# A change to a kernel

A Trainium2 kernel in raw Bass. Each change is traced through the code before it is run; then its result is given, and at the end why.

## The inputs

From the reference program:

~~~python
D_MODEL = 1024
BATCH = 1
SEQ = 1024
DEPTH = 1
DEC_BATCH = 1
DEC_SEQ = 256
PAST_LEN = 128
F32 = jnp.float32
HEAD_DIM = 64
MIX_WIDTH = D_MODEL
N_HEADS_A = MIX_WIDTH // (2 * HEAD_DIM)
WIDTH_A = N_HEADS_A * HEAD_DIM
N_HEADS_B = MIX_WIDTH // (2 * HEAD_DIM)
N_KV_B = N_HEADS_B // 4
WIDTH_B = N_HEADS_B * HEAD_DIM
KV_WIDTH_B = N_KV_B * HEAD_DIM
IN_COLS = 3 * WIDTH_A + WIDTH_B + 2 * KV_WIDTH_B
SPLITS = (WIDTH_A, 2 * WIDTH_A, 3 * WIDTH_A, 3 * WIDTH_A + WIDTH_B, 3 * WIDTH_A + WIDTH_B + KV_WIDTH_B)
DILATED_PATTERNS = ((128, 1), (512, 4), (2048, 16))
ROPE_THETA = 500000.0
ROPE_DIMS_A = HEAD_DIM // 4
AXIAL_THETA = 10000.0
GRID_W = 64
Q_BLOCK = 128
N_GROUPS = 4
EXPERTS_PER_GROUP = 8
N_EXPERTS = N_GROUPS * EXPERTS_PER_GROUP
TOP_K_IN_GROUP = 2
D_EXPERT = D_MODEL // 2
MOE_BLOCK = 128
EPS = 1e-6
NEG = -1e30
kernel_name = 'hybrid_dilated_axial_hmoe_encoder'
_drawn_inputs = setup_inputs
def setup_inputs(seed: int = 0) -> dict:
    key = jax.random.key(seed)
    ks = jax.random.split(key, 26)
    D = D_MODEL
    nrm = jax.random.normal
    return {
        'x_prompt': nrm(ks[0], (BATCH, SEQ, D), F32),
        'x_sample': nrm(ks[1], (DEC_BATCH, DEC_SEQ, D), F32),
        'c_prompt': nrm(ks[2], (BATCH, D), F32),
        'c_sample': nrm(ks[3], (DEC_BATCH, D), F32),
        'ln1_g': 1.0 + 0.05 * nrm(ks[4], (DEPTH, D), F32),
        'ln2_g': 1.0 + 0.05 * nrm(ks[5], (DEPTH, D), F32),
        'w_ada': 0.5 * D ** -0.5 * nrm(ks[6], (DEPTH, D, 6 * D), F32),
        'b_ada': 0.02 * nrm(ks[7], (DEPTH, 6 * D), F32),
        'w_in': D ** -0.5 * nrm(ks[8], (DEPTH, D, IN_COLS), F32),
        'w_out': MIX_WIDTH ** -0.5 * nrm(ks[9], (DEPTH, MIX_WIDTH, D), F32),
        'qn_g': 1.0 + 0.05 * nrm(ks[10], (DEPTH, HEAD_DIM), F32),
        'kn_g': 1.0 + 0.05 * nrm(ks[11], (DEPTH, HEAD_DIM), F32),
        'on_a_g': 1.0 + 0.05 * nrm(ks[12], (DEPTH, WIDTH_A), F32),
        'on_b_g': 1.0 + 0.05 * nrm(ks[13], (DEPTH, WIDTH_B), F32),
        'w_rg': D ** -0.5 * nrm(ks[14], (DEPTH, D, N_GROUPS), F32),
        'b_rg': 0.01 * nrm(ks[15], (DEPTH, N_GROUPS), F32),
        'w_re': D ** -0.5 * nrm(ks[16], (DEPTH, D, N_EXPERTS), F32),
        'b_re': 0.01 * nrm(ks[17], (DEPTH, N_EXPERTS), F32),
        'w1': D ** -0.5 * nrm(ks[18], (DEPTH, N_EXPERTS, D, D_EXPERT), F32),
        'w3': D ** -0.5 * nrm(ks[19], (DEPTH, N_EXPERTS, D, D_EXPERT), F32),
        'w2': D_EXPERT ** -0.5 * nrm(ks[20], (DEPTH, N_EXPERTS, D_EXPERT, D), F32),
        'lnf_g': 1.0 + 0.05 * nrm(ks[21], (D,), F32),
        'w_adaf': 0.5 * D ** -0.5 * nrm(ks[22], (D, 2 * D), F32),
        'b_adaf': 0.02 * nrm(ks[23], (2 * D,), F32),
    }
def setup_inputs(seed=0):
    import zlib
    import numpy as np
    out = dict(_drawn_inputs(seed))
    spreads = {}
    factors = {'ln1_g': 4.974,
     'ln2_g': 3.299,
     'qn_g': 8.0,
     'kn_g': 8.0,
     'on_a_g': 4.43,
     'on_b_g': 4.625,
     'b_rg': 37.895,
     'b_re': 8.0}
    for name, (base, spread) in spreads.items():
        noise = np.random.default_rng([zlib.crc32(name.encode()), seed]).standard_normal(out[name].shape)
        drawn = base * np.exp(spread * noise) if base else spread * noise
        out[name] = jnp.asarray(drawn.astype(out[name].dtype))
    for name, factor in factors.items():
        out[name] = (out[name] * factor).astype(out[name].dtype)
    return out
~~~

## The kernel

This version passes the check below. Parts that the changes do not touch are left out, as marked.

~~~python
from contextlib import ExitStack
import numpy as np
import concourse.bass as bass
from concourse import mybir
F32 = mybir.dt.float32
F32R = mybir.dt.float32r
BF16 = mybir.dt.bfloat16
I32 = mybir.dt.int32
ALU = mybir.AluOpType
ACT = mybir.ActivationFunctionType
AX = mybir.AxisListType
P = 128
D = 1024
KC = D // P
S0, S1 = 1024, 256
T = S0 + S1
NT = T // P
NT0 = S0 // P
HD = 64
NHA = NHB = 8
# ... lines 21 to 26 left out
HALF = 512
SCALE = HD ** -0.5
VW = HD + 1
BW = HD + 2
VA = NHA * VW
WIN = 256
NOV = (2 * T) // P - 1
NBLK = NE + NOV
NRAW, NEXTRA = 12, 8
BLOCKS = [(0, 512), (512, 1024), (1024, 1536), (1536, 2048), (2048, 2304)]
# ... lines 37 to 43 left out
        self.eng.wait_ge(self.sem, self.base + self.n)
    def enter(self, i, per):
        self.kept, self.per = self.base + self.n, per
        self.base, self.n = i * per + self.kept, 0
    def leave(self, times):
        assert self.n == self.per, (self.n, self.per)
        self.base, self.n = self.kept + times * self.per, 0
class Memory:
    def __init__(self, nc, ctx, prefix, retired):
        self.nc, self.ctx, self.prefix, self.owned, self.retired = nc, ctx, prefix, [], retired
        ctx.callback(self.release)
    def release(self):
        self.retired.extend(self.owned)
    def block(self):
        self.clear_retired()
        return self.ctx.enter_context(self.nc.Block())
    def clear_retired(self):
        if self.retired:
            self.nc.clear_and_free_semaphores(self.retired)
            self.retired.clear()
    def sb(self, name, shape, dt=F32):
        return self.ctx.enter_context(self.nc.sbuf_tensor(f"{self.prefix}_{name}", shape, dt))
    def ps(self, name, shape=(P, 512), dt=F32):
        return self.ctx.enter_context(self.nc.psum_tensor(f"{self.prefix}_{name}", list(shape), dt))
    def sem(self, name):
        self.owned.append(self.nc.alloc_semaphore(f"{self.prefix}_{name}"))
        return self.owned[-1]
    def sems(self, name, n):
        return [self.sem(f"{name}{i}") for i in range(n)]
def make_identity(nc, eng, ident, sem):
    eng.memset(ident[:], 0.0).then_inc(sem, 1)
# ... lines 75 to 77 left out
def stage_modulation(nc, retired, w_hi, w_lo, cT, first, x_all, c_all, w_ada, b_ada, ln1_g, w_in, rope_tab, qn_g, kn_g, mods):
# ... lines 79 to 83 left out
    with ExitStack() as ctx:
        m = Memory(nc, ctx, "mod", retired)
# ... lines 86 to 96 left out
        def split_low(eng, n, made):
            k, half = divmod(n, 2)
            cols = slice(half * WHALF, (half + 1) * WHALF)
# ... lines 100 to 137 left out
        def _(act):
            act.wait_ge(c_loaded, 16)
            act.activation(c_sb[:], c_sb[:], ACT.Silu).then_inc(silued, 1)
            for n in range(NWC):
# ... lines 142 to 144 left out
                act.copy(w_hi[:, k, half * WHALF:(half + 1) * WHALF], ring[:, i % NR, :]).then_inc(hi_ready, 1)
# ... lines 146 to 193 left out
def stage_projection(nc, retired, w_hi, w_lo, cT, first, x_all, mods, rope_tab, w_ada, b_ada, w_adaf, b_adaf, ln2_g, lnf_g, q_dram, k_dram, v_dram):
    CW, KS, NR = 256, 4, 2
    with ExitStack() as ctx:
        m = Memory(nc, ctx, "prj", retired)
# ... lines 198 to 208 left out
        tp = m.ps("tp", (P, D))
        pp = [m.ps(f"pp{n}") for n in range(4)]
        names = ("const_made", "ss_ready", "ms_ready", "rstd_ready", "h_mul", "h_ready", "tp_ready",
                 "hi_ready", "hT_ready", "reduced", "ms8_ready", "rs8_ready", "dve_own")
        (const_made, ss_ready, ms_ready, rstd_ready, h_mul, h_ready, tp_ready, hi_ready, hT_ready, reduced,
# ... lines 214 to 218 left out
        PLACE = (slice(0, 512), slice(512, 1024), None, slice(1024, 1536), slice(1536, 1792))
        vectors = [(w_ada, b_ada, v * D, {4: ln2_g}.get(v)) for v in range(2, 6)] + [(w_adaf, b_adaf, 0, None), (w_adaf, b_adaf, D, lnf_g)]
# ... lines 221 to 226 left out
        PLACES = [(t, n) for t in range(NT) for n in ((3, 4, 0, 1, 2) if t == LAST else (0, 1, 2, 3, 4))]
        PLACE_OF = {place: g for g, place in enumerate(PLACES)}
# ... lines 229 to 234 left out
        def tiles(eng, body):
            for t in range(NT):
                body(t, t % 2, t // 2, int(t + 1 >= NT0), t == LAST)
# ... lines 238 to 241 left out
        def _(sp):
# ... lines 243 to 254 left out
            def load_bias(i):
                v, part = PARTS[i]
                _, b, c0, norm = vectors[v]
                cols = slice(c0 + part * CW, c0 + (part + 1) * CW)
# ... lines 259 to 276 left out
            def body(t, b, u, s_next, last):
# ... lines 278 to 281 left out
                if peeled and t == NT0 - 2:
                    sp.wait_ge(h_ready, NT0)
                    first.load_mods(sp, mods, 1)
                for n in order(last):
# ... lines 286 to 303 left out
                    rows = values[:].rearrange("p h d -> p (h d)") if n == 2 else stage[:, PLACE[n]]
                    sp.dma_start(dst[bass.ts(t, P), c:c + w], rows).then_inc(stored[n], 16)
# ... lines 306 to 335 left out
        def _(act):
            def square(t, b, u):
                act.wait_ge(x_loaded[b], (u + 1) * 16)
                if not isinstance(t, int) or t:
                    act.wait_ge(tp_ready, t)
                act.activation(h[:], x[:, b, :], ACT.Square, scale=D ** -0.5, accum_out=ss[:, b:b + 1]).then_inc(ss_ready, 1)
            def split_hi(t, b):
                act.wait_ge(tp_ready, t + 1)
                act.copy(hT_hi[:, b].rearrange("p k t -> p (k t)")[:, 0:HALF], tp[:, 0:HALF])
                act.copy(hT_hi[:, b].rearrange("p k t -> p (k t)")[:, HALF:D], tp[:, HALF:D]).then_inc(hi_ready, 1)
            square(0, 0, 0)
            split_hi(0, 0)
            def body(t, b, u, s_next, last):
                if not last:
                    square(t + 1, 1 - b, u + b)
                for n in order(last):
                    lo, hi = BLOCKS[n]
                    act.wait_ge(proj_ready[n], t + 1)
                    act.wait_ge(stored[n], (t + 1) * (16 if n < 4 else 32))
                    if n == 2:
                        act.copy(values[:, :, 0:HD], pp[PLACE_OF[t, n] % 4][:].rearrange("p (h d) -> p h d", d=HD)).then_inc(copied[n], 1)
                    else:
                        act.copy(stage[:, PLACE[n]], pp[PLACE_OF[t, n] % 4][:, 0:hi - lo]).then_inc(copied[n], 1)
                    if n >= 3:
                        w = (512, 128)[n - 3]
                        act.wait_ge(staged[7 - n], t + 1)
                        act.activation(sq[:, 0:w], pp[PLACE_OF[t, n] % 4][:, 0:w], ACT.Square, scale=HD ** -0.5).then_inc(squared[n], 1)
# ... lines 363 to 369 left out
        def _(dve):
# ... lines 371 to 378 left out
            def split_lo(t, b):
                dve.wait_ge(hi_ready, t + 1)
                dve.tensor_tensor(hT_lo[:, b].rearrange("p k t -> p (k t)"), tp[:],
# ... lines 382 to 395 left out
            def norm_b(t, b, u, n, last):
# ... lines 397 to 414 left out
                for c in range(2):
                    step = dve.tensor_tensor(s5[:, :, :, c, :], v5[:, :, :, 1 - c, :],
                                             sin[:, :, c, :].unsqueeze(1).to_broadcast([P, H, 2, 16]), ALU.mult)
                own.did(step)
# ... lines 419 to 449 left out
        def _(pe):
            def transposes(t):
# ... lines 452 to 454 left out
                for k in range(KC):
                    mm = pe.transpose(tp[:, k * P:(k + 1) * P], h[:, k:D:KC], ident[:])
                mm.then_inc(tp_ready, 1)
# ... lines 458 to 472 left out
            def body(t, b, u, s_next, last):
                pe.wait_ge(hT_ready, t + 1)
                for n in order(last):
                    lo, hi = BLOCKS[n]
                    if PLACE_OF[t, n] >= 4:
                        t0, n0 = PLACES[PLACE_OF[t, n] - 4]
                        pe.wait_ge(bank_read[n0], t0 + 2)
                    for k in range(KC):
                        for a, w in ((hT_hi, w_hi), (hT_hi, w_lo), (hT_lo, w_hi)):
                            mm = pe.matmul(pp[PLACE_OF[t, n] % 4][:, 0:hi - lo], a[:, b, k, :], w[:, k, lo:hi],
# ... lines 483 to 508 left out
def stage_dilated(nc, retired, ahead, kT_b, kL_b, v2_b, parts_b, qT_b, ident_f, ident, fold, q_dram, k_dram, v_dram, count_tab, branches, y_dram):
    near_dram, far_dram = branches
    HP, STEPS = NHA // 2, NT0 + 1
    LAST = NHA * STEPS
    PAD = 64
    KW = PAD + S0 + PAD + S1
    SAMPLE = PAD + S0 + PAD
    NGR = STEPS
    with ExitStack() as ctx:
        m = Memory(nc, ctx, "dil", retired)
        flat = ahead.raw[:].rearrange("p s d -> p (s d)")
        sizes = (NT * 2 * P, NT * 2 * P, 7 * WIN, WIN, (NT0 + 1) * VA)
        q, k, counts, zeros, v_near = (flat[:, sum(sizes[:i]):sum(sizes[:i + 1])] for i in range(len(sizes)))
        q, k = (z.rearrange("p (t n) -> p t n", n=2 * P) for z in (q, k))
        counts, v_near = counts.rearrange("p (n w) -> p n w", w=WIN), v_near.rearrange("p (t h d) -> p t h d", h=NHA, d=VW)
        far_k, far_l = m.sb("far_k", [P, 2, 4, WIN], F32R), m.sb("far_l", [P, 2, 4, WIN], F32R)
        parts_k = m.sb("parts_k", [P, 2, NT, 4, HD], F32R)
        parts_q = m.sb("parts_q", [P, 2, NT, 2, HD], F32R)
        qT, kT, kL = m.sb("qT", [P, 2, T], F32R), m.sb("kT", [P, 2, KW], F32R), m.sb("kL", [P, 2, KW], F32R)
        v_far, v_sam = m.sb("v_far", [P, NT0, NHA, VW]), m.sb("v_sam", [P, 2, NHA, VW])
        s, prob, pT = m.sb("s", [P, 2, 2, WIN]), m.sb("prob", [P, 2, 2, WIN]), m.sb("pT", [P, 2, 4, P])
        ob = m.sb("ob", [P, 2, STEPS, 2, BW])
        warm = m.sb("warm", [P, 1])
        sc = [m.ps(f"sc{i}") for i in range(2)]
        tp = [m.ps(f"tp{i}") for i in range(2)]
        op = [m.ps(f"op{i}") for i in range(2)]
        gp = [m.ps(f"gp{i}") for i in range(2)]
        names = ("id_made", "id_ready", "zeros_made", "pads_made", "zeros_stored", "counts_loaded", "v_loaded", "kv_loaded",
                 "qb_loaded", "k_hi", "q_hi", "k_lo", "q_lo", "b_hi", "b_lo", "turned", "turn_kept", "scores_ready", "masked",
                 "exped", "tp_ready", "pT_kept", "pv_ready", "o_kept")
        (id_made, id_ready, zeros_made, pads_made, zeros_stored, counts_loaded, v_loaded, kv_loaded, qb_loaded, k_hi, q_hi,
         k_lo, q_lo, b_hi, b_lo, turned, turn_kept, scores_ready, masked, exped, tp_ready, pT_kept, pv_ready, o_kept
         ) = (m.sem(n) for n in names)
        q_loaded, k_loaded, stored = m.sems("q_loaded", HP), m.sems("k_loaded", HP), m.sems("stored", 2)
        block = m.block()
        def turns(i):
            return i // 3, 4 * (i % 3), min(4, NT - 4 * (i % 3))
        TURNS_B = [(0, "k", 0), (0, "k", 4), (0, "low", 0), (0, "low", 4), (0, "q", 0), (1, "k", 0), (1, "k", 4), (1, "low", 0),
                   (1, "low", 4), (None, "k", NT0), (None, "low", NT0)]
        def far_copy(h, i):
            what, t0, w = turns(i)
            dst = (far_k, far_l)[what][:, h % 2, :, t0 * P // 4:(t0 + w) * P // 4]
            return dst, gp[(NGR * h + i) % 2][:, 0:w * P].rearrange("p (m c) -> p c m", c=4)
        def turns_at(i):
            return range((3 * i + 1) // 2, (3 * i + 4) // 2) if i < 6 else ()
        def turns_b_at(i):
            return range(i, i + 1) if i < 7 else range(2 * i - 7, 2 * i - 5)
        @block.sync
        def _(sp):
            def load_heads(hp):
                cols, at = slice(hp * P, (hp + 1) * P), slice(hp % 2 * P, (hp % 2 + 1) * P)
                if hp >= 2:
                    sp.wait_ge(k_lo, 2 * hp - 2)
                    sp.wait_ge(q_lo, 2 * hp - 2)
                sp.dma_start(k[:, :, at], k_dram[:, cols].rearrange("(t p) n -> p t n", p=P)).then_inc(k_loaded[hp], 16)
                sp.dma_start(q[:, :, at], q_dram[:, cols].rearrange("(t p) n -> p t n", p=P)).then_inc(q_loaded[hp], 16)
            load_heads(0)
            sp.dma_start(counts.rearrange("p n w -> p (n w)"), count_tab).then_inc(counts_loaded, 16)
            va = v_dram[:, 0:VA]
            sp.wait_ge(pads_made, 5)
            sp.dma_start(v_near[64:P, 0].rearrange("p h d -> p (h d)"), va[0:64, :]).then_inc(v_loaded, 16)
            sp.dma_start(v_near[:, 1:NT0].rearrange("p t h d -> p t (h d)"), va[64:S0 - 64, :].rearrange("(t p) n -> p t n", p=P)
                         ).then_inc(v_loaded, 16)
            sp.dma_start(v_near[0:64, NT0].rearrange("p h d -> p (h d)"), va[S0 - 64:S0, :]).then_inc(v_loaded, 16)
# ... lines 573 to 575 left out
            sp.dma_start(v_sam[:].rearrange("p t h d -> p t (h d)"), va[S0:T, :].rearrange("(t p) n -> p t n", p=P)
                         ).then_inc(v_loaded, 16)
            load_heads(1)
            for h in range(NHA):
# ... lines 580 to 590 left out
                for g in range(2):
                    sp.wait_ge(o_kept, 3 * h + 2 + g)
                    sp.dma_start(far_dram[g * 512:(g + 1) * 512, h, :].rearrange("(p c) d -> p c d", c=4),
                                 ob[:, b, 4 * g:4 * g + 4, 1, :]).then_inc(stored[b], 16)
                sp.dma_start(near_dram[0:S0, h, :].rearrange("(t p) d -> p t d", p=P), ob[:, b, 0:NT0, 0, :]).then_inc(stored[b], 16)
                sp.dma_start(near_dram[S0:T, h, :].rearrange("(t p) d -> p t d", p=P), ob[:, b, NT0, :, :]).then_inc(stored[b], 16)
                if 1 <= h < NHA - 1:
# ... lines 598 to 600 left out
                    sp.dma_start(y_dram[first * P:end * P, :].rearrange("(p b) (r d) -> p (b r) d", p=P, d=WIN),
                                 zeros[:].unsqueeze(1).to_broadcast([P, (end - first) * D // WIN, WIN])).then_inc(zeros_stored, 16)
# ... lines 603 to 606 left out
        def _(pool):
            make_identity(nc, pool, ident_f, id_made)
            pool.memset(v_near[:, 0], 0.0).then_inc(pads_made, 1)
            pool.memset(v_near[:, NT0], 0.0).then_inc(pads_made, 1)
            pool.memset(zeros[:], 0.0).then_inc(zeros_made, 1)
            for h in range(NHA):
                cols = slice(h % 4 * HD, (h % 4 + 1) * HD)
# ... lines 614 to 628 left out
            for kv in range(NKVB):
                step = pool.tensor_tensor(v2_b[:, :, kv, 1, :], q[:, :, kv * HD:(kv + 1) * HD], v2_b[:, :, kv, 0, :].bitcast(F32),
                                          ALU.subtract)
            step.then_inc(b_lo, 1)
        @block.scalar
        def _(act):
            def split_hi(h):
                cols = slice(h % 4 * HD, (h % 4 + 1) * HD)
# ... lines 637 to 639 left out
                for c in range(2):
                    step = act.copy(parts_k[:, h % 2, :, c, :], k[:, :, cols])
                step.then_inc(k_hi, 1)
                act.wait_ge(q_loaded[h // 2], 16)
                act.copy(parts_q[:, h % 2, :, 0, :], q[:, :, cols]).then_inc(q_hi, 1)
            def split_hi_b(kv):
                act.wait_ge(kv_loaded, 32)
                act.wait_ge(turned, NGR * (NHA - 1 + kv))
                for c in range(2):
                    step = act.copy(parts_k[:, kv, :, c, :], k[:, :, kv * HD:(kv + 1) * HD])
                step.then_inc(b_hi, 1)
                if kv == 0:
                    act.wait_ge(qb_loaded, 16)
                    act.copy(parts_b[:, :, 0, :].rearrange("p (t a) d -> p t a d", a=2), q[:, 0:4, P:2 * P].rearrange("p t (a d) -> p t a d", d=HD)).then_inc(b_hi, 1)
                    return
                for i in range(NKVB):
                    step = act.copy(v2_b[:, :, i, 0, :], q[:, :, i * HD:(i + 1) * HD])
                step.then_inc(b_hi, 1)
            def keep_turned(h, i):
                n = NGR * h + i
                what, t0, w = turns(i)
                act.wait_ge(turned, n + 1)
                if i == 0 and h >= 2:
                    act.wait_ge(scores_ready, STEPS * (h - 1))
                if what == 2:
                    act.copy(qT[:, h % 2, t0 * P:(t0 + w) * P], gp[n % 2][:, 0:w * P]).then_inc(turn_kept, 1)
                    return
                c = SAMPLE if t0 == NT0 else PAD + t0 * P
                if t0 < NT0:
                    act.copy(*far_copy(h, i))
                if what == 0:
                    act.copy(kT[:, h % 2, c:c + w * P], gp[n % 2][:, 0:w * P]).then_inc(turn_kept, 1)
                else:
                    act.copy(kL[:, h % 2, c:c + w * P], gp[n % 2][:, 0:w * P]).then_inc(turn_kept, 1)
            def keep_turned_b(i):
                n = NGR * NHA + i
                kv, what, t0 = TURNS_B[i]
                act.wait_ge(turned, n + 1)
                if what == "q":
                    act.copy(qT_b[:].rearrange("p h t -> p (h t)"), gp[n % 2][:]).then_inc(turn_kept, 1)
                    return
                dst = kT_b if what == "k" else kL_b
                if kv is None:
                    act.copy(dst[:, :, S0:T], gp[n % 2][:].rearrange("p (k t) -> p k t", k=NKVB)).then_inc(turn_kept, 1)
                else:
                    act.copy(dst[:, kv, t0 * P:(t0 + 4) * P], gp[n % 2][:]).then_inc(turn_kept, 1)
            def exp(n):
                h, i = divmod(n, STEPS)
                act.wait_ge(masked, n + 1)
                if n >= 2:
                    act.wait_ge(tp_ready, n - 1)
                for x in range(2):
                    step = act.activation(prob[:, n % 2, x, :], s[:, n % 2, x, :], ACT.Exp, bias=ob[:, h % 2, i, x, HD + 1:BW], scale=-1.0)
                step.then_inc(exped, 1)
            act.wait_ge(zeros_made, 1)
            act.activation(warm[:], zeros[:, 0:1], ACT.Exp)
            split_hi(0)
            act.wait_ge(pads_made, 5)
            for i in range(NGR):
                keep_turned(0, i)
            split_hi(1)
            exp(0)
            for n in range(LAST):
                h, i = divmod(n, STEPS)
                if n + 1 < LAST:
                    exp(n + 1)
                if h + 1 < NHA:
                    for j in turns_at(i):
# ... lines 708 to 719 left out
        def _(dve):
            dve.wait_ge(id_made, 2)
            dve.tensor_copy(ident[:], ident_f[:]).then_inc(id_ready, 1)
            dve.tensor_tensor(fold[:], ident_f[:, 0:HD], ident_f[:, HD:P], ALU.add).then_inc(id_ready, 1)
            dve.memset(parts_k[:, :, :, 3, :].bitcast(F32), 0.0).then_inc(pads_made, 1)
            for z in (kT, kL):
                dve.memset(z[:, :, 0:PAD].bitcast(F32), 0.0)
                dve.memset(z[:, :, PAD + S0:SAMPLE].bitcast(F32), 0.0).then_inc(pads_made, 1)
            def mask(n):
                h, i = divmod(n, STEPS)
                if n == 0:
                    dve.wait_ge(counts_loaded, 16)
                if i == 0 and h >= 2:
                    dve.wait_ge(stored[h % 2], 64 * (h // 2))
                dve.wait_ge(scores_ready, n + 1)
                if n >= 2:
                    dve.wait_ge(exped, n - 1)
                for x in range(2):
                    if i == NT0:
                        table = 5 + x
                    elif x == 0:
                        table = 0 if i == 0 else 2 if i == NT0 - 1 else 1
                    else:
                        table = 3 + i // 4
                    step = dve.tensor_tensor_reduce(s[:, n % 2, x, :], sc[n % 2][:, x * WIN:(x + 1) * WIN], counts[:, table, :], -SCALE, 3e38,
                                                    ALU.add, ALU.min, ob[:, h % 2, i, x, HD + 1:BW])
                step.then_inc(masked, 1)
            def keep_pT(n):
                dve.wait_ge(tp_ready, n + 1)
                if n >= 2:
                    dve.wait_ge(pv_ready, n - 1)
                dve.tensor_copy(pT[:, n % 2].rearrange("p c t -> p (c t)"), tp[n % 2][:]).then_inc(pT_kept, 1)
            def keep_o(g):
                h, j = divmod(g, 3)
                dve.wait_ge(pv_ready, 3 * (g + 1))
                dve.tensor_copy(ob[:, h % 2, 3 * j:3 * j + 3, :, 0:VW],
                                op[g % 2][:, 0:6 * VW].rearrange("p (s x d) -> p s x d", x=2, d=VW)).then_inc(o_kept, 1)
            mask(0)
            mask(1)
# ... lines 759 to 766 left out
        def _(pe):
            def turn(h, i):
                n = NGR * h + i
                what, t0, w = turns(i)
# ... lines 771 to 773 left out
                for t in range(w):
                    if what == 2:
                        src = parts_q[:, h % 2, t0 + t].rearrange("p a d -> p (a d)")
                    elif what == 0:
                        src = parts_k[:, h % 2, t0 + t, 0:2].rearrange("p a d -> p (a d)")
                    else:
                        src = parts_k[:, h % 2, t0 + t, 2:4].rearrange("p a d -> p (a d)")
                    mm = pe.transpose(gp[n % 2][:, t * P:(t + 1) * P].bitcast(F32R), src, ident[:])
                mm.then_inc(turned, 1)
            def turn_b(i):
                n = NGR * NHA + i
                kv, what, t0 = TURNS_B[i]
                pe.wait_ge(b_lo, 2 if what == "q" else 1 if kv == 0 else 3)
                pe.wait_ge(turn_kept, n - 1)
                for j in range(4):
                    of, t = (j // 2, NT0 + j % 2) if kv is None else (kv, t0 + j)
# ... lines 790 to 793 left out
                    else:
                        src = parts_k[:, of, t, 2:4].rearrange("p a d -> p (a d)")
                    mm = pe.transpose(gp[n % 2][:, j * P:(j + 1) * P].bitcast(F32R), src, ident[:])
                mm.then_inc(turned, 1)
            def scores(n):
                h, i = divmod(n, STEPS)
                b = h % 2
                if i == 0:
                    pe.wait_ge(turn_kept, NGR * (h + 1))
                if n >= 2:
                    pe.wait_ge(masked, n - 1)
                for x in range(2):
                    near_keys = slice(SAMPLE, SAMPLE + WIN) if i == NT0 else slice(i * P, i * P + WIN)
                    hi, lo = kT[:, b, near_keys], kL[:, b, near_keys]
                    if i == NT0:
                        rows = slice(S0 + x * P, S0 + (x + 1) * P)
                    elif x == 0:
                        rows = slice(i * P, (i + 1) * P)
                    else:
                        g, c = divmod(i, 4)
                        rows = slice(g * 512 + c, (g + 1) * 512, 4)
                        hi, lo = far_k[:, b, c, :], far_l[:, b, c, :]
                    out = sc[n % 2][:, x * WIN:(x + 1) * WIN]
                    pe.matmul(out, qT[:, b, rows], hi, start=True, stop=False)
                    mm = pe.matmul(out, qT[:, b, rows], lo, start=False, stop=True)
                mm.then_inc(scores_ready, 1)
            def p_transposes(n):
                pe.wait_ge(exped, n + 1)
                if n >= 2:
                    pe.wait_ge(pT_kept, n - 1)
                for j in range(4):
                    mm = pe.transpose(tp[n % 2][:, j * P:(j + 1) * P], prob[:, n % 2, j // 2, (j % 2) * P:(j % 2 + 1) * P], ident_f[:])
                mm.then_inc(tp_ready, 1)
            def values(n):
                h, i = divmod(n, STEPS)
                g = n // 3
                pe.wait_ge(pT_kept, n + 1)
                if n == 0:
                    pe.wait_ge(v_loaded, 16 * 6)
                if n % 3 == 0 and g >= 2:
                    pe.wait_ge(o_kept, g - 1)
                for x in range(2):
                    c = (2 * (n % 3) + x) * VW
                    for j in range(2):
                        if i == NT0:
                            v = v_sam[:, j, h, :]
# ... lines 840 to 843 left out
                        mm = pe.matmul(op[g % 2][:, c:c + VW], pT[:, n % 2, 2 * x + j, :], v, start=(j == 0), stop=(j == 1))
# ... lines 845 to 851 left out
            for n in range(LAST):
                h, i = divmod(n, STEPS)
# ... lines 854 to 865 left out
def stage_grouped(nc, retired, ahead, w_out, on_a_g, on_b_g, x_all, kT, kL, v2, parts0, qT0, ident_f, ident, fold, q_dram, branches, o_dram):
    near_dram, far_dram = branches
    G = NHB // NKVB
    TILES = (0, 1, 2, NT0, 3, 4, NT0 + 1, 5, 6, 7)
    MAIN = [tile < NT0 for tile in TILES]
    UNITS = [(t, kv) for t in range(NT) for kv in range(NKVB)]
    STEPS = [(u, hh) for u, (t, _) in enumerate(UNITS) for hh in (range(G) if MAIN[t] else (None,))]
    LAST, NU = len(STEPS), len(UNITS)
    FIRST_OF = {u: min(n for n, (w, _) in enumerate(STEPS) if w == u) for u in range(NU)}
    END_OF = {u: max(n for n, (w, _) in enumerate(STEPS) if w == u) + 1 for u in range(NU)}
    def chunks(u):
        return (NT0, 0) if MAIN[UNITS[u][0]] else (2, NT0)
# ... lines 878 to 881 left out
    with ExitStack() as ctx:
        m = Memory(nc, ctx, "gqa", retired)
        q = m.sb("q", [P, 2, WA])
        parts, qT = (parts0, m.sb("parts", [P, NHB, 2, HD], F32R)), (qT0, m.sb("qT", [P, G, P], F32R))
        s, prob = m.sb("s", [P, 2, S0]), m.sb("prob", [P, 2, S0])
        p_hi, p_lo = m.sb("p_hi", [P, 2, NT0, G, P], F32R), m.sb("p_lo", [P, 2, NT0, G, P], F32R)
# ... lines 888 to 890 left out
        near, far = m.sb("near", [P, 2, NHA, BW]), m.sb("far", [P, 2, NHA, BW])
# ... lines 892 to 895 left out
        sc = [m.ps(f"sc{i}", (P, S0)) for i in range(2)]
        tp = [m.ps(f"tp{i}") for i in range(2)]
        ot, gp = m.ps("ot"), m.ps("gp")
        names = ("consts", "mso_ready", "rso_ready", "normed", "q_hi", "q_lo", "used", "qT_kept", "scores_ready", "masked", "exped",
                 "pv_ready", "oT_kept", "rden_ready", "o_ready", "gapped", "weighted", "summed", "rsum_ready", "merged", "lowest")
        (consts, mso_ready, rso_ready, normed, q_hi, q_lo, used, qT_kept, scores_ready, masked, exped, pv_ready, oT_kept, rden_ready,
         o_ready, gapped, weighted, summed, rsum_ready, merged, lowest) = (m.sem(n) for n in names)
        tp_ready, hi_kept, lo_kept = m.sems("tp_ready", 2), m.sems("hi_kept", 2), m.sems("lo_kept", 2)
# ... lines 904 to 907 left out
        for n, (u, hh) in enumerate(STEPS):
# ... lines 909 to 915 left out
        def halves(dst, u, hh, half):
            c = NT0 // 2
            if hh is not None:
                return dst[:, u % 2, half * c:(half + 1) * c, hh, :], tp[half][:].rearrange("p (c t) -> p c t", t=P)
            return (dst[:, u % 2, 0:2, 2 * half:2 * half + 2, :], tp[half][:].rearrange("p (h c t) -> p c h t", h=2, t=P))
        @block.sync
        def _(sp):
            def load_q(t):
                sp.dma_start(q[:, t % 2, :], q_dram[TILES[t] * P:(TILES[t] + 1) * P, WA:2 * WA]).then_inc(q_loaded[t % 2], 16)
            def load_branches(t):
                rows = slice(TILES[t] * P, (TILES[t] + 1) * P)
                sp.dma_start(near[:, t % 2], near_dram[rows]).then_inc(parts_loaded[t % 2], 16)
                if MAIN[t]:
                    sp.dma_start(far[:, t % 2], far_dram[rows]).then_inc(parts_loaded[t % 2], 16)
# ... lines 930 to 1000 left out
        def _(act):
            def exp(n):
                u, hh = STEPS[n]
                act.wait_ge(masked, n + 1)
                if n >= 2:
                    act.wait_ge(tp_ready[1], n - 1)
                if hh is not None:
                    act.activation(prob[:, n % 2, :], s[:, n % 2, :], ACT.Exp, bias=neg_max[:, u % 2, hh:hh + 1], scale=-1.0,
                                   accum_out=den[:, u % 4, hh:hh + 1]).then_inc(exped, 1)
                    return
                for j in range(G):
                    c = slice(j * S1, (j + 1) * S1)
                    step = act.activation(prob[:, n % 2, c], s[:, n % 2, c], ACT.Exp, bias=neg_max[:, u % 2, j:j + 1], scale=-1.0,
                                          accum_out=den[:, u % 4, j:j + 1])
                step.then_inc(exped, 1)
            def keep_hi(n):
                u, hh = STEPS[n]
                for half in range(2):
                    act.wait_ge(tp_ready[half], n + 1)
                    if hh in (0, None) and u >= 2 and half == 0:
                        act.wait_ge(pv_ready, u - 1)
                    act.copy(*halves(p_hi, u, hh, half)).then_inc(hi_kept[half], 1)
            def keep_q(n):
                for kind, u in shared_at(n):
                    if kind != "fold":
                        act.wait_ge(used, TURN[kind, u] + 1)
                        act.copy(qT[u % 2][:].rearrange("p h t -> p (h t)"), gp[:]).then_inc(qT_kept, 1)
            def weigh(t):
# ... lines 1029 to 1031 left out
                act.activation(weight[:], gap[:], ACT.Exp).then_inc(weighted, 1)
            def keep_oT(u):
# ... lines 1034 to 1036 left out
                act.copy(oT[:, u % 2].rearrange("p h t -> p (h t)"), ot[:]).then_inc(oT_kept, 1)
            exp(0)
            for n in range(LAST):
                u, hh = STEPS[n]
# ... lines 1041 to 1051 left out
        def _(dve):
            dve.wait_ge(consts, 2)
            def mask(n):
                u, hh = STEPS[n]
                dve.wait_ge(scores_ready, n + 1)
                if n >= 2:
                    dve.wait_ge(exped, n - 1)
                for j in (range(G) if hh is None else (hh,)):
                    c = slice(j * S1, (j + 1) * S1) if hh is None else slice(0, S0)
                    w = S1 if hh is None else S0
                    step = dve.tensor_tensor_reduce(s[:, n % 2, c], sc[n % 2][:, c], zero[:].to_broadcast([P, w]), -SCALE, 3e38,
                                                    ALU.add, ALU.min, neg_max[:, u % 2, j:j + 1])
                step.then_inc(masked, 1)
            def keep_lo(n):
                u, hh = STEPS[n]
                for half in range(2):
                    dve.wait_ge(hi_kept[half], n + 1)
                    lo, src = halves(p_lo, u, hh, half)
                    hi, _ = halves(p_hi, u, hh, half)
                    dve.tensor_tensor(lo, src, hi.bitcast(F32), ALU.subtract).then_inc(lo_kept[half], 1)
            def rden_of(u):
                if u >= 2:
                    dve.wait_ge(o_ready, u - 1)
                dve.wait_ge(exped, END_OF[u])
                dve.reciprocal(rden[:, u % 2, :], den[:, u % 4, :]).then_inc(rden_ready, 1)
            def take_o(u):
# ... lines 1078 to 1082 left out
                dve.tensor_tensor(o[:, t % 2, 1, kv * G * HD:(kv + 1) * G * HD].rearrange("p (h d) -> p h d", d=HD),
                                  gp[:, 0:G * HD].rearrange("p (h d) -> p h d", d=HD),
# ... lines 1085 to 1117 left out
            for n in range(LAST):
                u, hh = STEPS[n]
# ... lines 1120 to 1143 left out
        def _(pe):
            def scores(n):
                u, hh = STEPS[n]
# ... lines 1147 to 1151 left out
                if hh is not None:
                    for c in range(0, S0, HALF):
                        out = sc[n % 2][:, c:c + HALF]
                        pe.matmul(out, qT[u % 2][:, hh, :], kT[:, kv, c:c + HALF], start=True, stop=False)
                        mm = pe.matmul(out, qT[u % 2][:, hh, :], kL[:, kv, c:c + HALF], start=False, stop=True)
                else:
                    for j in range(G):
                        out = sc[n % 2][:, j * S1:(j + 1) * S1]
                        pe.matmul(out, qT[u % 2][:, j, :], kT[:, kv, S0:T], start=True, stop=False)
                        mm = pe.matmul(out, qT[u % 2][:, j, :], kL[:, kv, S0:T], start=False, stop=True)
                mm.then_inc(scores_ready, 1)
            def p_transposes(n):
                pe.wait_ge(exped, n + 1)
                c = NT0 // 2
                for half in range(2):
                    if n:
                        pe.wait_ge(lo_kept[half], n)
                    for i in range(c):
                        mm = pe.transpose(tp[half][:, i * P:(i + 1) * P], prob[:, n % 2, (half * c + i) * P:(half * c + i + 1) * P], ident_f[:])
                    mm.then_inc(tp_ready[half], 1)
            def values(u, part, of):
# ... lines 1173 to 1179 left out
                lo, hi = part * n_ch // of, (part + 1) * n_ch // of
                for c in range(lo, hi):
# ... lines 1182 to 1187 left out
            def use(kind, u):
# ... lines 1189 to 1195 left out
                if kind == "fold":
                    pe.wait_ge(oT_kept, u + 1)
                    for j in range(G):
                        mm = pe.matmul(gp[:, j * HD:(j + 1) * HD], oT[:, u % 2, j, :], fold[:], start=True, stop=True)
                else:
# ... lines 1201 to 1203 left out
                    for j in range(G):
                        mm = pe.transpose(gp[:, j * P:(j + 1) * P].bitcast(F32R),
# ... lines 1206 to 1209 left out
            for n in range(LAST):
                u, hh = STEPS[n]
# ... lines 1212 to 1224 left out
def stage_output(nc, retired, ahead, w1, w3, logits, o_dram, x_all, mods, w_rg, b_rg, w_re, b_re,
                 x1, h2_dram):
    NL = NG + NE
    with ExitStack() as ctx:
        m = Memory(nc, ctx, "out", retired)
# ... lines 1230 to 1240 left out
        tp, tp2 = m.ps("tp", (P, D)), m.ps("tp2", (P, D))
        yp = [m.ps(f"yp{i}") for i in range(2)]
        lp = m.ps("lp")
        names = ("consts", "w_consts", "hi_ready", "lo_ready", "mods_loaded", "tp_ready", "oT_hi_ready", "oT_ready",
                 "gated", "x1_ready", "ss_ready", "ms_ready", "rstd_ready", "h2_mul", "h2_ready", "tp2_ready", "h2T_ready",
                 "logits_ready", "logits_kept", "carried", "h2_stored")
        (consts, w_consts, hi_ready, lo_ready, mods_loaded, tp_ready, oT_hi_ready, oT_ready, gated, x1_ready, ss_ready,
# ... lines 1248 to 1253 left out
        def tiles(eng, body):
# ... lines 1255 to 1258 left out
            for t in range(2 * LOOPS + 1, NT):
                body(t, t % 2, t // 2, int(t >= NT0))
# ... lines 1261 to 1263 left out
        def _(sp):
# ... lines 1265 to 1275 left out
            def body(t, b, u, s):
# ... lines 1277 to 1282 left out
                if isinstance(t, int) and t == NT0 - 1:
# ... lines 1284 to 1286 left out
            sp.wait_ge(tp_ready, NT)
# ... lines 1288 to 1305 left out
        def _(act):
            act.wait_ge(gain_loaded, 32)
            act.sem_inc(h2_stored, 16)
            def weights_hi(i):
                c, k = divmod(i, KC)
                cols = slice(c * HALF, (c + 1) * HALF)
                act.wait_ge(raw_loaded[k], 16)
                act.activation(w_hi[:, k, cols], wraw[:, k, cols], ACT.Copy, scale=gain[:, k:k + 1]).then_inc(hi_ready, 1)
            def split_hi(t, b):
                act.wait_ge(tp_ready, t + 1)
                for c in (0, HALF):
                    step = act.copy(oT_hi[:, b].rearrange("p k t -> p (k t)")[:, c:c + HALF], tp[:, c:c + HALF])
                step.then_inc(oT_hi_ready, 1)
            def keep_h2T(t):
                act.wait_ge(tp2_ready, t + 1)
                for c in (0, HALF):
                    step = act.copy(h2T[:].rearrange("p k t -> p (k t)")[:, c:c + HALF], tp2[:, c:c + HALF])
                step.then_inc(h2T_ready, 1)
# ... lines 1324 to 1327 left out
            def body(t, b, u, s):
# ... lines 1329 to 1334 left out
                act.activation(sq[:], x1[:, bass.ts(t, D)], ACT.Square, scale=D ** -0.5, accum_out=ss[:]).then_inc(ss_ready, 1)
# ... lines 1336 to 1338 left out
        def _(dve):
            dve.sem_inc(logits_kept, 1)
            def weights_lo(i):
                c, k = divmod(i, KC)
                cols = slice(c * HALF, (c + 1) * HALF)
# ... lines 1344 to 1346 left out
            def split_lo(t, b):
                dve.wait_ge(oT_hi_ready, t + 1)
                dve.tensor_tensor(oT_lo[:, b].rearrange("p k t -> p (k t)"), tp[:],
# ... lines 1350 to 1384 left out
        def _(pe):
            def transposes(t, b, u):
# ... lines 1387 to 1389 left out
                for k in range(KC):
                    mm = pe.transpose(tp[:, k * P:(k + 1) * P], o[:, b, k:D:KC], ident[:])
                mm.then_inc(tp_ready, 1)
# ... lines 1393 to 1429 left out
def stage_route(nc, retired, extra, extra_loaded, xg, x_loaded, h2_dram, w2, w3, logits, gates, slots, tokens, overflow):
# ... lines 1431 to 1433 left out
    with ExitStack() as ctx:
        m = Memory(nc, ctx, "rt", retired)
# ... lines 1436 to 1443 left out
        rows = m.sb("rows", [P, 2], I32)
# ... lines 1445 to 1455 left out
        before = m.sb("before", [P, NT + 1, NE], BF16)
# ... lines 1457 to 1463 left out
        tp = m.ps("tp")
        own_sem, consts, subbed, exped, d_ready, e_ready, sel_ready, pos_ready, places_ready, tokens_ready, tokens_kept, rows_ready, blk_ready = (
            m.sem(n) for n in ("own", "consts", "subbed", "exped", "d_ready", "e_ready", "sel_ready", "pos_ready",
# ... lines 1467 to 1469 left out
        def _(pool):
# ... lines 1471 to 1486 left out
            pool.tensor_copy(rows[:], tokens[:, 0:2]).then_inc(rows_ready, 1)
            pool.wait_ge(rows_ready, 1)
            for e in range(2):
                pool.indirect_dma_start(xg[:, e, :], None, h2_dram, bass.IndirectOffsetOnAxis(ap=rows[:, e:e + 1], axis=0)
                                        ).then_inc(x_loaded[e], 16)
        @block.sync
        def _(sp):
            for n in range(NEXTRA):
                w, k = (w2[0], FE // P) if n < NEXTRA // 2 else (w3[1], KC)
                rows = slice(n, n + 1) if n < NEXTRA // 2 else slice(2 * n - NEXTRA, 2 * n - NEXTRA + 2)
                sp.dma_start(extra[:, n, :], w.rearrange("(p k) n -> p k n", k=k)[:, rows, :].rearrange("p k n -> p (k n)")
                             ).then_inc(extra_loaded[n], 16)
        @block.scalar
        def _(act):
            act.wait_ge(subbed, 1)
            act.activation(t4[:], t4[:], ACT.Exp).then_inc(exped, 1)
            act.wait_ge(d_ready, 1)
            act.activation(v2[:], v2[:], ACT.Exp).then_inc(e_ready, 1)
        @block.vector
        def _(dve):
# ... lines 1507 to 1535 left out
            for t in range(NT):
                step = dve.tensor_tensor(before[:, t + 1, :], before[:, t, :], sel[:, t, :], ALU.add)
                if t < NT - 1:
                    do(step)
            step.then_inc(sel_ready, 1)
            dve.wait_ge(exped, 1)
# ... lines 1542 to 1584 left out
            dve.tensor_copy(tokens[:], tp[:, 0:NBLK]).then_inc(tokens_kept, 1)
# ... lines 1586 to 1592 left out
        def _(pe):
# ... lines 1594 to 1598 left out
            for n in range(NCH * NT):
                if n % NT == 0:
                    pe.wait_ge(places_ready, n // NT + 1)
                mm = pe.matmul(tp[:, 0:NB2], at_place[:, n, :], in_blk[:, n, :], start=(n == 0), stop=(n == NCH * NT - 1))
            mm.then_inc(tokens_ready, 1)
def stage_experts(nc, retired, xg, x_loaded, ident, raw, raw_loaded, extra, extra_loaded, tokens, overflow, h2_dram, w1, w3, w2, y_dram):
    FC = FE // P
    CH, NSPL = D, 6
    with ExitStack() as ctx:
        m = Memory(nc, ctx, "exp", retired)
        w_hi, w_lo = m.sb("w_hi", [P, NSPL, CH], F32R), m.sb("w_lo", [P, NSPL, CH], F32R)
        rows = m.sb("rows", [P, 2], I32)
# ... lines 1611 to 1615 left out
        py, txp = m.ps("py", (P, D)), m.ps("txp", (P, D))
# ... lines 1617 to 1708 left out
        def _(pool):
            def gather(e, b):
                pool.tensor_copy(rows[:, b:b + 1], tokens[:, bass.ds(e, 1)]).then_inc(rows_ready, 1)
                pool.wait_ge(rows_ready, e - 1)
                pool.sem_inc(carried, 1)
                pool.indirect_dma_start(xg[:, b, :], None, h2_dram, bass.IndirectOffsetOnAxis(ap=rows[:, b:b + 1], axis=0)
# ... lines 1715 to 1721 left out
            def over(j):
                pool.wait_ge(o_y_stored, 16 * (j + 1))
                pool.sem_inc(carried, 1)
                pool.tensor_copy(rows[:, 0:1], tokens[:, bass.ds(NE + j, 1)]).then_inc(o_rows_ready, 1)
                pool.wait_ge(o_rows_ready, j + 1)
                pool.sem_inc(carried, 1)
                pool.indirect_dma_start(x_over, None, h2_dram, bass.IndirectOffsetOnAxis(ap=rows[:, 0:1], axis=0)
# ... lines 1729 to 1731 left out
        def _(act):
            act.sem_inc(y_stored, 16)
            def split_hi(e, c):
# ... lines 1735 to 1740 left out
                act.copy(w_hi[:, to, :], src).then_inc(hi_done, 1)
            def split_xT(e, b):
                act.wait_ge(tx_ready, e + 1)
                act.copy(xT_hi[:, b].rearrange("p k t -> p (k t)"), txp[:]).then_inc(xT_hi_ready, 1)
            def split_hT(e):
                act.wait_ge(th_ready, e + 1)
                act.copy(hT_hi[:].rearrange("p k t -> p (k t)"), thp[:]).then_inc(hT_hi_ready, 1)
# ... lines 1748 to 1752 left out
            def keep_y(e):
                act.wait_ge(used, number(e + 1, 7) + 1)
                act.wait_ge(y_stored, 16 * (e + 1))
                act.copy(y[:], py[:]).then_inc(y_kept, 1)
# ... lines 1757 to 1782 left out
            def over(j):
# ... lines 1784 to 1786 left out
                act.copy(y[:], py[:]).then_inc(o_y_kept, 1)
# ... lines 1788 to 1917 left out
def stage_combine(nc, retired, raw, ident, gates, slots, x1, y_dram, mods, out):
    NY, NM, AHEAD = 3, 3, 4
    with ExitStack() as ctx:
        m = Memory(nc, ctx, "fin", retired)
# ... lines 1922 to 1932 left out
        def seq(t):
            return int(t >= NT0)
# ... lines 1935 to 1951 left out
        def _(pool):
# ... lines 1953 to 1960 left out
            for t in range(NT):
# ... lines 1962 to 1968 left out
                c = slice(t % 2, t % 2 + 1)
                pool.tensor_tensor(rstd[:, c], ms[:, c], neghalf[:], ALU.pow).then_inc(rstd_ready, 1)
        @block.scalar
        def _(act):
            for t in range(NT):
                for i in range(2):
                    step = act.activation(gate[:, t, i, :], ident[:], ACT.Copy, scale=gates[:, i, t:t + 1])
                step.then_inc(gate_ready, 1)
            act.wait_ge(eps_made, 1)
            for t in range(NT):
# ... lines 1979 to 1985 left out
                act.activation(sq[:], ys[:, t % NY, :], ACT.Square, scale=D ** -0.5, accum_out=ms[:, t % 2:t % 2 + 1]
                               ).then_inc(ms_ready, 1)
        @block.vector
        def _(dve):
            dve.memset(ys[:, :, D:D + 1], (EPS * D) ** 0.5).then_inc(eps_made, 1)
            def sum_rows(t):
                v = ys[:, t % NY, 0:D]
                dve.wait_ge(mixed, t + 1)
                if t in (0, NT0):
# ... lines 1995 to 2001 left out
            for t in range(NT):
# ... lines 2003 to 2005 left out
                if t in (0, NT0):
# ... lines 2007 to 2025 left out
def hybrid_encoder_kernel(nc, x_all, c_all, ln1_g, ln2_g, w_ada, b_ada, w_in, w_out, qn_g, kn_g, on_a_g, on_b_g,
# ... lines 2027 to 2031 left out
    branches = scratch("near", (T, NHA, BW)), scratch("far", (S0, NHA, BW))
# ... lines 2033 to 2035 left out
    with ExitStack() as ctx:
        m = Memory(nc, ctx, "in", retired)
# ... lines 2038 to 2044 left out
    with ExitStack() as ctx:
# ... lines 2046 to 2048 left out
        ident_f, ident, fold = ahead.ident, m.sb("ident", [P, P], F32R), m.sb("fold", [P, HD])
# ... lines 2050 to 2070 left out
def rope_table():
# ... lines 2072 to 2076 left out
    for S in (S0, S1):
# ... lines 2078 to 2080 left out
        cc, sc = angles(pos % 64, HD // 2, 10000.0)
# ... lines 2082 to 2116 left out
~~~

## The check

Each version is built for the chip and then run in the instruction-level simulator with its race detector on. The run must end, and the outputs must be finite and agree with the reference within bounds. A version can fail by a data race, a semaphore race, a deadlock, NaN or inf, wrong values, a read of memory that it has not written, or a refusal by the build. The simulator fills memory that was never written with NaN and refuses most reads of bytes that still belong to an earlier tile.

## Change 1, to the kernel above

~~~diff
--- before.py
+++ after.py
@@ -56,7 +56,7 @@
         self.retired.extend(self.owned)
     def block(self):
         self.clear_retired()
-        return self.ctx.enter_context(self.nc.Block())
+        return self.ctx.enter_context(self.nc.Block(no_gpsimd_drain=True))
     def clear_retired(self):
         if self.retired:
             self.nc.clear_and_free_semaphores(self.retired)
~~~

### Trace

1. The diff has one hunk. In `Memory.block`, `self.nc.Block()` becomes `self.nc.Block(no_gpsimd_drain=True)`. Every stage that calls `m.block()` is touched. No shape, buffer, PSUM bank, index, wait or increment written by the kernel changes. By its name, the flag drops the Pool drain at the block's end, while the other engines' drains and the meeting of engines would remain. The builder's exact behaviour is not printed.

2. What could the drain have covered? The Trainium skill's PSUM page says that a sequencer instruction waits only for earlier work to be dispatched, while a drain waits for the engine to go idle. Without it, Pool work from stage N could still run when stage N+1 reuses the SBUF. Each stage's last Pool work therefore needs another order, such as a semaphore that somebody waits on within the stage.

3. Dilated stage, start: the identity increments `id_made`, and Vector runs `dve.wait_ge(id_made, 2)`. The two `v_near` memsets increment `pads_made`. Vector adds 1 for `parts_k` and 2 for `kT`, `kL`, so the total is 2 + 1 + 2 = 5, matched by `sp.wait_ge(pads_made, 5)` and `act.wait_ge(pads_made, 5)`. The zeros memset is met by `act.wait_ge(zeros_made, 1)`. All are observed.

4. Dilated stage, middle and end: Pool's per-head low parts carry `k_lo` and `q_lo`; SP waits for `2 * hp - 2` of each before reloading, 2 at hp=2 and 4 at hp=3. The last Pool work is the subtract into `v2_b` with `step.then_inc(b_lo, 1)`. `turn_b` waits for 2 for "q", 1 for kv=0 and 3 otherwise, so the final increment to 3 is observed by TensorE before its last turns. TensorE then carries this order through its own end of block.

5. Combine stage: Pool's visible last instruction per tile is the `ALU.pow` with `rstd_ready`. Its consumer is in omitted Vector lines. The output depends on this value, but the closing wait is not printed.

6. Route stage: the last Pool work is `pool.tensor_copy(rows[:], tokens[:, 0:2]).then_inc(rows_ready, 1)`, then `pool.wait_ge(rows_ready, 1)`, then two indirect DMAs with `x_loaded[e]`. The copy is complete before Pool's sequencer proceeds. The data go to `xg`, allocated outside the stage, and `x_loaded` is passed on to the experts stage, so neither is released with route's `Memory`.

7. The offsets `rows` do belong to route's `Memory`. Could the experts stage overwrite them while a Q7 core still reads them? The experts stage allocates `w_hi` and `w_lo`, each 6 * 1024 * 4 = 24576 bytes per partition, and Scalar fills `w_hi` from `raw`, which may not need `x_loaded`. The DMA page says that Q7 cores generate the descriptors. If the drain alone closed that read, the overlap would be unordered. The addresses depend on omitted allocations, and the intervening `block` calls `clear_retired` first, whose ordering is not printed. This stays an open possible race.

8. Is the data transfer itself newly exposed? SP's loads into `extra` in the same stage have no wait there either; their completion is carried by `extra_loaded[n]` into the next stage. A Pool DMA likewise reports through 16 increments on `x_loaded[e]`, and those increments do not depend on a Pool drain.

9. Can the clear of retired semaphores meet a late Pool increment? In dilated, the printed totals for `pads_made`, `id_made`, `zeros_made` and `b_lo` are waited to their final values. In route, `rows_ready` reaches 1 and is waited at 1. `x_loaded` is not owned by `m`. No late increment is visible.

10. Experts stage: the gather waits `rows_ready` at `e - 1`, with e apparently starting at 2, hence 1, 2, and on to the last. Overflow rows wait `o_rows_ready` at `j + 1`. The gathers must land before their rows are used; those waits are in omitted lines. `pool.sem_inc(carried, 1)` is sequencer work and needs no datapath drain.

11. Nothing changes for operands, space or arithmetic, and removing a drain adds no circular wait. The riskiest newly exposed access is the indirect DMA's read of route's `rows` against early experts writes; `rows_ready` closes its producer side and `x_loaded` its completion, but the reuse side is not visible. All other printed final Pool work is observed by a semaphore. The forecast is a pass with moderate confidence, and a data race over `rows` is the leading alternative.

Verdict before the run: it passes the check (chance of passing: 62 in 100).

### Result

The version failed with a data race.

~~~text
RaceCondition: Single-core race (core 0)
WRITE(ahead_raw) without proper synchronization with prior op READ(ahead_raw) which is Pool instruction #106, but this WRITE is only synchronized with Pool instructions through #105. The current op is SDMA packets on HWDGE queue of SP (qSPDynamicHW) engines 0,1,2,3,4,5,6,7,8,9,10,11,12,13,14,15 (#285 on engine 0).
Prior Instruction I-3691 :  PL TensorTensor wait:S[dil_b_hi]>=4 out=[dt.float32r@kv_v2_set+64:[[2560, 128], [256, 10], [1, 64]]] in=[dt.float32@ahead_raw_set:[[12288, 128], [256, 10], [1, 64]], dt.float32@kv_v2_set:[[2560, 128], [256, 10], [1, 64]]] op=AluOpType.subtract 
Current Instruction I-6474 :  SP DMACopy out=[dt.float32@ahead_raw_set:[[12288, 128], [1, 1024]]] in=[dt.float32@in_w_out_set:[[8192, 128], [1, 1024]]] queue=qSPDynamicHW mode=Copy oob_is_err=True cce_op=AluOpType.bypass single_packet=False ant_dge_precooked=True  update:S[ahead_w_loaded0]+=16
~~~

## Trying a fix

The message's Pool #106, I-3691, is the `kv` 0 subtract into `v2_b`: its read of `ahead_raw` has no offset. Later SP's I-6474 loads `w_out` there, ordered only through #105. Step 4 took 3 for the final `b_lo`. Scalar's `split_hi_b` makes two `b_hi` increments per `kv`, hence `dil_b_hi` at 4; likely Pool answers the first three one for one, making the closing `step.then_inc(b_lo, 1)` the fourth. TensorE waits only for 3, so `no_gpsimd_drain=True` leaves both subtracts unmet. Somebody must wait for 4 before the block ends; `turn_b`'s sample turns also order TensorE, a likely reader of `v2_b`. Route leaves its gathers' reads of `rows` equally unobserved (step 7); waits on `x_loaded` supply that order.

~~~diff
--- before.py
+++ after.py
@@ -784,5 +784,5 @@
                 n = NGR * NHA + i
                 kv, what, t0 = TURNS_B[i]
-                pe.wait_ge(b_lo, 2 if what == "q" else 1 if kv == 0 else 3)
+                pe.wait_ge(b_lo, 2 if what == "q" else 1 if kv == 0 else 3 if kv == 1 else 4)
                 pe.wait_ge(turn_kept, n - 1)
                 for j in range(4):
@@ -1490,4 +1490,6 @@
                 pool.indirect_dma_start(xg[:, e, :], None, h2_dram, bass.IndirectOffsetOnAxis(ap=rows[:, e:e + 1], axis=0)
                                         ).then_inc(x_loaded[e], 16)
+            for e in range(2):
+                pool.wait_ge(x_loaded[e], 16)
         @block.sync
         def _(sp):
~~~

The fourth `b_lo` follows both subtracts, so TensorE carries their completion to the block's end. It adds no circle: Pool needs only `b_hi` at 4, which Scalar reaches before any sample turn is kept. The route waits count each gather's own 16 and follow both issues, so they should end. The count of 4 rests partly on left-out lines, and unprinted Pool work in projection, grouped or output may hide another race. Chance of passing: 72 in 100.

The patched version passed the check.

The run confirms that `b_lo` reaches 4, a count partly guessed from left-out lines, and that this wait cures the reported race; the patched version was not run on a chip. Not "equally unobserved": route's gathers report on `x_loaded`, which goes on to experts. No run tested either change of the patch without the other. The `x_loaded` waits order more than the message asks: Pool now waits within route until both gathers have landed.

## Why change 1 failed

A write needs an order after the completion of every earlier read of the bytes it replaces. Here the block-end Pool drain alone supplied it. The Trainium skill's PSUM page says that sequencer instructions wait only for dispatch. A chip could therefore let the DMA replace `q` before the subtract reads it, corrupting the low part of V; timing may hide it.

The trace in hindsight. Step 4 went wrong at "so the final increment to 3 is observed by TensorE". It took the highest printed wait for the highest count. TensorE never transposes `v2_b` in this stage's printed turns, so its waits had no reason to cover that subtract. `q` being a slice of `ahead.raw`, which outlives the stage, pointed to the exposed read.

Step 9 repeats the error by counting `b_lo` among totals "waited to their final values". Step 11 inherits both.

Step 7 suspected the right mechanism on another buffer, `rows`, and left it open. No run settles that pair: the patched version puts waits on `x_loaded` in front of it.

To carry over. When a block-end drain of one engine is removed, count that engine's increments to the last and find a wait that cannot pass without it, or another order from its last instructions to the next stage's conflicting accesses. Compare this with what the next stage writes into buffers that its last instructions read, aliases of longer-lived memory included.
